# A change to a kernel

A Trainium2 kernel in raw Bass. Each change is traced through the code before it is run; then its result is given, and at the end why.

## The inputs

From the reference program:

~~~python
D_MODEL = 1024
BATCH = 1
SEQ = 512
DEPTH = 1
DEC_BATCH = 8
DEC_SEQ = 4
PAST_LEN = 4096
PAGE_SIZE = 128
CONF_DIM = D_MODEL // 2
CONF_KW = 31
SSM_DINNER = D_MODEL
SSM_HEADDIM = 64
SSM_HEADS = SSM_DINNER // SSM_HEADDIM
SSM_GROUPS = 2
SSM_DSTATE = 128
SSM_KW = 4
SSM_CHUNK = 128
SSM_CONV_DIM = SSM_DINNER + 2 * SSM_GROUPS * SSM_DSTATE
GMLP_DIM = D_MODEL // 2
GMLP_GROUPS = 4
GMLP_CHUNK = 128
D_FF = 2816
FFN_KW = 3
N_BRANCH = 3
EPS = 1e-6
IN_DIM = 2 * CONF_DIM + SSM_DINNER + SSM_CONV_DIM + SSM_HEADS + 2 * GMLP_DIM
kernel_name = "hybrid_conformer_ssd_gmlp_decoder_step"
~~~

The reference program's inputs, by name, type and shape:

~~~text
x_prompt: float32 [1, 512, 1024]
x_sample: float32 [8, 4, 1024]
state_conv_a: float32 [1, 8, 30, 512]
state_ssm: float32 [1, 8, 16, 64, 128]
state_conv_ssm: float32 [1, 8, 3, 1536]
state_conv_ffn: float32 [1, 8, 2, 2816]
norm1_g: float32 [1, 1024]
w_in: float32 [1, 1024, 4624]
w_gate: float32 [1, 1024, 3072]
b_gate: float32 [1, 3072]
conf_conv_w: float32 [1, 31, 512]
conf_conv_b: float32 [1, 512]
conf_ln_g: float32 [1, 512]
conf_ln_b: float32 [1, 512]
conf_w_out: float32 [1, 512, 1024]
ssm_conv_w: float32 [1, 4, 1536]
ssm_conv_b: float32 [1, 1536]
ssm_dt_bias: float32 [1, 16]
ssm_a_log: float32 [1, 16]
ssm_d: float32 [1, 16]
ssm_norm_g: float32 [1, 1024]
ssm_w_out: float32 [1, 1024, 1024]
gmlp_ln_g: float32 [1, 512]
gmlp_ln_b: float32 [1, 512]
gmlp_w_s: float32 [1, 4, 128, 128]
gmlp_b_s: float32 [1, 4, 128]
gmlp_w_out: float32 [1, 512, 1024]
w_o: float32 [1, 1024, 1024]
norm2_g: float32 [1, 1024]
ffn_w_up: float32 [1, 1024, 5632]
ffn_conv_w: float32 [1, 3, 2816]
ffn_conv_b: float32 [1, 2816]
ffn_w_down: float32 [1, 2816, 1024]
final_norm_g: float32 [1024]
~~~

## The kernel

This version passes the check below. Parts that the changes do not touch are left out, as marked.

~~~python
from contextlib import ExitStack
import numpy as np
import concourse.bass as bass
from concourse import mybir
F32 = mybir.dt.float32
F32R = mybir.dt.float32r
ACT = mybir.ActivationFunctionType
ALU = mybir.AluOpType
P = 128
D, SEQ, NB, TS = 1024, 512, 8, 4
SMP = NB * TS
TOK = SEQ + SMP
HALF = TOK // 2
KD = D // P
CONF, CKW = 512, 31
HEADS, HD, STATE, SKW, XBC = 16, 64, 128, 4, 1536
FF, FKW = 2816, 3
NF = FF // P
FFA = 12
FFB = NF - FFA
CH = 128
NCH = SEQ // CH
EPS = 1e-6
SLOTS = 4
WARM = (24, 2, 3, 8)
SAMPLES_AFTER = (0, 0, 0, 1, 1, 2, 2, 2)
H0_BUFS = 4
# ... lines 28 to 34 stand in the diff
ELEM = KD * P
PHASES = [
    ("A", 2, (8, 8, 8, 8), 1),
    ("VU", 2, (8, 8, 8, 8), 1),
    ("X", 3, (8, 8, 8, 8), 1),
    ("G2", 4, (8, 4, 8, 4), 1),
    ("G0", 4, (8, 4, 8, 4), 1),
    ("Z", 2, (8, 8, 8, 8), 1),
    ("G1", 4, (8, 8, 8, 8), 1),
    ("WO", 2, (8, 8, 8, 8), 1),
    ("U1", 6, (8, 8, 8, 8), 1),
    ("D1", 4, (6, 6, 6, 6), 2),
    ("U2", 5, (8, 8, 8, 8), 1),
    ("D2", 4, (5, 5, 5, 5), 2),
]
class Phase:
    def __init__(self, name, quads, kb, per_block, quad0, pair0):
        self.name, self.quads, self.kb, self.per_block = name, quads, kb, per_block
        self.quad0, self.pair0 = quad0, pair0
        self.pairs_per_quad = 2 // per_block
    def pair(self, i, s):
        if self.per_block == 2:
            return i + self.pair0
        return i * 2 + (self.pair0 + s // 2)
    def acc(self, s):
        return s // 2 if self.per_block == 2 else s % 2
def phases():
    out, q, p = {}, 0, 0
    for name, quads, kb, per_block in PHASES:
        out[name] = Phase(name, quads, kb, per_block, q, p)
        q += quads
        p += quads * (2 // per_block)
    return out
PARAM_BLOCKS = [("norm1_g", KD), ("b_gate", 3 * KD), ("conf_w", 4 * CKW), ("conf_b", 4), ("conf_ln_g", 4),
                ("conf_ln_b", 4), ("ssm_w", 12 * SKW), ("ssm_b", 12), ("ssm_g", KD), ("ssm_d", KD),
                ("gmlp_ln_g", 4), ("gmlp_ln_b", 4), ("norm2_g", KD), ("ffn_w", NF * FKW), ("ffn_b", NF),
                ("final_g", KD)]
PARAM_AT, _n = {}, 0
for _name, _k in PARAM_BLOCKS:
    PARAM_AT[_name] = _n
    _n += _k
N_PARAM = _n
def line(k):
    return k - 1 + SEQ + NB * (k - 1 + TS)
def loop(e, lo, hi, body):
    if hi - lo == 1:
        body(lo)
    elif hi > lo:
        with e.Fori(lo, hi) as i:
            body(i)
# ... lines 85 to 94 left out
def build(nc, ins, outs):
    ph = phases()
    order = [x[0] for x in PHASES]
    with ExitStack() as ctx:
# ... lines 99 to 101 left out
        def sem(name):
            if name not in sems:
                sems[name] = ctx.enter_context(nc.semaphore(name))
            return sems[name]
# ... lines 106 to 113 left out
        mixed = sb("mixed", [P, KD, TOK])
        ca = sb("ca", [P, 4, TOK])
        temps = sb("temps", [P, 6, 576])
# ... lines 117 to 131 left out
        with ExitStack() as early:
            part0, part1, part2 = (early.enter_context(nc.sbuf_tensor(f"part{n}", [P, 8 * TOK], F32))
# ... lines 134 to 148 left out
        v_sb = mixed[:, 0:4]
        (line_a,) = carve(part1, (P, 4, line(CKW)))
        vnat, ws_t, bs, ws_s = carve(part2, (P, 5, CONF), (P, 4, CH), (P, 4, CH), (SMP, 4, SMP))
# ... lines 152 to 158 left out
        z_s = vnat[:, 0].rearrange("p (a n) -> p a n", n=SMP)[:, 0:KD]
# ... lines 160 to 168 left out
        def T(r, n=TOK):
            return temps[:, r, 0:n]
        dt_rows = temps[0:HEADS, 5, 0:TOK]
# ... lines 172 to 174 left out
        misc = ctx.enter_context(nc.psum_tensor("misc", [P, 4, 512], F32))
# ... lines 176 to 225 left out
        def split_hi(act, p, i, s):
            n = p.kb[s] * P
            act.wait_ge(w_landed[s], i * 16 + (p.quad0 + 1) * 16)
            act.activation(w_split[:, s, 0, 0:n], w_raw[:, s, 0:n], ACT.Copy).then_inc(w_hi[s], 1)
# ... lines 230 to 324 left out
        def _(sp):
# ... lines 326 to 331 left out
            for j in range(4):
                sp.dma_start(samples(line_a[:, j], CKW - 1 + SEQ, CKW)[:, :, 0:CKW - 1],
# ... lines 334 to 353 left out
            for j in range(4):
                sp.dma_start(outs["conv_a_p"][:, j], line_a[:, j, SEQ:SEQ + CKW - 1]).then_inc(sem("stored_a"), 16)
                sp.dma_start(outs["conv_a_s"][:, j], samples(line_a[:, j], CKW - 1 + SEQ, CKW)[:, :, TS:])\
# ... lines 357 to 402 left out
        def _(pool):
# ... lines 404 to 415 left out
            def history(hist, f, par, k, conv, taps, done):
                wait(pool, conv, f * taps - taps)
                pool.tensor_copy(samples(temps[:, par], k - 1 + SEQ, k)[:, :, 0:k - 1], pick(hist, f)).then_inc(done, 1)
            def tails(tail, f, par, k, done):
                n = k - 1
                dst = pick(tail, f)
                pool.tensor_copy(dst[:, 0:n], temps[:, par, SEQ:SEQ + n]).then_inc(done, 1)
                pool.tensor_copy(dst[:, n:].rearrange("p (b t) -> p b t", b=NB),
                                 samples(temps[:, par], n + SEQ, k)[:, :, TS:]).then_inc(done, 1)
            pool.memset(eps[:, :], EPS).then_inc(sem("eps_set"), 1)
            pool.memset(temps[0:64, 5, 0:TOK], 0.0).then_inc(sem("rows_zero"), 1)
            pool.memset(line_a[:, :, 0:CKW - 1], 0.0).then_inc(sem("zeros_a"), 1)
# ... lines 428 to 438 left out
            pool.memset(temps[:, 0:2, 0:SKW - 1], 0.0).then_inc(sem("zeros_x"), 1)
            def merge(name, n0):
                p = ph[name]
                def work(i, r):
# ... lines 443 to 447 left out
                    pool.tensor_tensor(pick(mixed, j), pick(mixed, j), T(2), ALU.add).then_inc(sem("merged"), 1)
# ... lines 449 to 469 left out
            pool.memset(temps[:, 0:2, 0:FKW - 1], 0.0).then_inc(sem("zeros_f"), 1)
# ... lines 471 to 486 left out
        def _(act):
            def hi_blocks(name, n, src, dst):
                for j in range(n):
                    act.wait_ge(sem(name + "_f32"), j + 1)
                    act.activation(dst(j), src(j), ACT.Copy).then_inc(sem(name + "_hi"), 1)
# ... lines 492 to 508 left out
            split_hi(act, ph["A"], 0, 2)
            split_hi(act, ph["A"], 0, 3)
            def evac_a(i, s):
                if s % 2 == 0:
                    wait(act, acc_free[1], 2 * i + s // 2 - 1)
                    act.activation(halves(T(s // 2)), acc(0), ACT.Sigmoid).then_inc(acc_free[0], 1)
            act_phase(act, "A", evac_a, unroll=True)
            def evac_vu(i, s):
                a = s % 2
                act.activation(halves((v_sb if i == 0 else u_sb)[:, s]), acc(a), ACT.Gelu_apprx_tanh)\
                    .then_inc(acc_free[a], 1)
            act_phase(act, "VU", evac_vu, unroll=True)
            def to_line(a, r, k):
                for n, (src, dst) in enumerate(zip(acc_pieces(a), line_pieces(temps[:, r], k))):
                    ins_ = act.activation(dst, src, ACT.Copy)
                ins_.then_inc(acc_free[a], 1)
            def silu_x(j):
                cv = temps[:, 2 + j % 2]
                act.wait_ge(sem("x_conv"), (SKW - 1) * (j + 1))
                act.activation(xbc[:, j, 0:SEQ], cv[:, 0:SEQ], ACT.Silu, bias=param("ssm_b", j))
                act.activation(xbc[:, j, SEQ:TOK].rearrange("p (b t) -> p b t", b=NB),
                               conv_pieces(cv, SKW)[2], ACT.Silu, bias=param("ssm_b", j)).then_inc(sem("xbc_done"), 1)
            def evac_x(i, s):
                b = 4 * i + s
                wait(act, sem("x_conv"), (SKW - 1) * (b - 1))
                if b < 2:
                    act.wait_ge(acc_free[1], 4)
                act.activation(tail_x[:, b].rearrange("p (g t) -> p g t", g=NB + 1), acc_tails(s % 2, SKW), ACT.Copy)\
                    .then_inc(sem("tail_x"), 1)
                act.activation(samples(temps[:, s % 2], SKW - 1 + SEQ, SKW)[:, :, 0:SKW - 1], hist_x[:, b], ACT.Copy)
                to_line(s % 2, s % 2, SKW)
                act.wait_ge(acc_free[s % 2], ph["X"].pair(i, s) + 1)
                if b < 2:
                    act.wait_ge(sem("zeros_x"), 1)
                n = line(SKW) - SKW + 1
                act.activation(T(2 + s % 2, n), temps[:, s % 2, 0:n], ACT.Copy, scale=param("ssm_w", b * SKW))\
                    .then_inc(sem("x_first"), 1)
            def beside_x(i, s):
                b = 4 * i + s
                if b >= 1:
                    silu_x(b - 1)
                if b == 1:
                    root("gl", CONF)
                if b == 2:
                    act.wait_ge(sem("dt_sum"), 1)
                    act.activation(dt_rows[:, 0:SEQ], misc[0:HEADS, 2], ACT.Copy)
                    act.activation(dt_rows[:, SEQ:TOK], misc[0:HEADS, 1, 0:SMP], ACT.Copy).then_inc(sem("dt_rows"), 1)
                if b == 5:
                    act.wait_ge(sem("dt_abs"), 1)
# ... lines 558 to 569 stand in the diff
            def gmlp_hi(g):
                act.wait_ge(sem("gm_f32"), g + 1)
                act.activation(branch[:, gmlp_at(g)[0]], u_sb[:, g], ACT.Copy).then_inc(sem("gm_hi"), 1)
            act.wait_ge(sem("hist_landed"), 32)
            act_phase(act, "X", evac_x, unroll=True, between=beside_x)
            silu_x(11)
            def evac_branch(name, g, n0):
                def evac(i, s):
                    j = i * 2 + s // 2
                    if s % 2 == 0:
                        if g == 2:
                            wait(act, acc_free[1], ph["G2"].pair0 + j - 1 if j >= 2 else 0)
                        else:
                            wait(act, sem("merged"), j + (n0 - 1))
                        act.activation(halves(T(s // 2)), acc(0), ACT.Sigmoid,
                                       bias=param("b_gate", i * 2 + (8 * g + s // 2))).then_inc(acc_free[0], 1)
                    elif g != 2:
                        wait(act, sem("merged"), j + n0)
                        act.activation(halves(T(2)), acc(1), ACT.Copy).then_inc(acc_free[1], 1)
                return evac
            def beside_g2(i, s):
                if (i, s) == (0, 2):
                    act.wait_ge(sem("to_end_arg"), 2)
                    act.activation(small[:, TO_END], small[:, TO_END], ACT.Exp).then_inc(sem("dec_exp"), 1)
                    act.activation(small[:, DECAY, 0:NCH * HEADS], small[:, TOTAL, 0:NCH * HEADS], ACT.Exp)\
                        .then_inc(sem("dec_exp"), 1)
                if (i, s) == (0, 2):
                    act.wait_ge(sem("a_turned"), 1)
                    act.activation(a_split[0:HEADS, 0:SEQ], misc[0:HEADS, 2], ACT.Copy)
                    act.activation(a_split[0:HEADS, SEQ:TOK], misc[0:HEADS, 3, 256:256 + SMP], ACT.Copy)\
                        .then_inc(sem("a_hi"), 1)
                if (i, s) == (2, 0):
                    root("cf", CONF)
                if (i, s) in ((2, 2), (2, 3)):
                    for j in (2 * s - 4, 2 * s - 3):
                        act.wait_ge(sem("cf_scaled"), j + 1)
                        act.wait_ge(sem("stored_a"), 16 * 8)
                        act.activation(ca[:, j], ca[:, j], ACT.Silu, bias=param("conf_ln_b", j))\
                            .then_inc(sem("cf_f32"), 1)
                        act.wait_ge(sem("cf_f32"), j + 1)
                        act.activation(branch[:, conf_at(j)[0]], ca[:, j], ACT.Copy).then_inc(sem("cf_hi"), 1)
                if i == 3:
                    act.wait_ge(sem("cf_lo"), 4)
                    act.wait_ge(sem("xb_turned"), s + 1)
                    act.activation(bnat[:, s], misc[:, 2, 0:2 * STATE], ACT.Copy).then_inc(sem("bnat"), 1)
            act.wait_ge(sem("xbc_done"), 12)
            p = ph["G2"]
            ev = evac_branch("G2", 2, 0)
            for i in range(p.quads):
# ... lines 619 to 636 left out
            def beside_z(i, s):
                if (i, s) == (0, 1):
                    act.wait_ge(sem("xb_turned"), NCH + 1)
                    act.activation(b_stack[0:32], misc[0:SMP, 2, 0:2 * STATE], ACT.Copy)
                    act.activation(b_stack[32:64], misc[0:SMP, 2, 0:2 * STATE], ACT.Copy).then_inc(sem("bnat"), 1)
                if (i, s) == (0, 2):
                    act.wait_ge(sem("s_diff"), 1)
                    act.activation(temps[0:SMP, 4, 0:512], temps[0:SMP, 4, 0:512], ACT.Exp).then_inc(sem("s_exp"), 1)
                    act.activation(T(5, 512), misc[:, 0], ACT.Exp).then_inc(sem("s_exp"), 1)
                    act.wait_ge(sem("xw"), NCH + 1)
                    act.activation(xw_stack[0:32], xw_s, ACT.Copy)
                    act.activation(xw_stack[64:96], xw_s, ACT.Copy).then_inc(sem("xw_hi"), 1)
# ... lines 649 to 656 left out
            def merged_hi(blocks):
                for j in blocks:
                    act.wait_ge(sem("merged"), 9 + j)
                    act.activation(branch[:, mixed_at(j)[0]], mixed[:, j], ACT.Copy).then_inc(sem("mx_hi"), 1)
# ... lines 661 to 667 left out
            def up(name, f0):
                p = ph[name]
                def quad(i, ahead):
                    for r in range(2):
# ... lines 672 to 684 left out
                        act.activation(pick(branch, i * 2 + r), T(4 + r), ACT.Copy).then_inc(sem("f_hi"), 1)
# ... lines 686 to 699 left out
        def _(pe):
            def channel_sum(src, done):
                for half in range(2):
                    mm = pe.matmul(misc[:, half, 0:HALF], ones, src[:, tokens(half)], start=True, stop=True)
                mm.then_inc(done, 1)
            groups = [(h * HALF + o, n) for h in range(2) for o, n in ((0, P), (P, P), (HALF - P, HALF - 2 * P))]
            def token_sum(src):
                for c, (t0, _) in enumerate(groups):
                    mm = pe.matmul(misc[:, 3, c:c + 1], src[:, t0:t0 + P], ones[:, 0:1], start=True, stop=True)
                mm.then_inc(sem("rms_sum"), 1)
            def keep_warm(n):
                for _ in range(n):
                    pe.matmul(misc[:, 2, 0:P], ones, ident, start=True, stop=True)
            def spread_rms(name):
                pe.wait_ge(sem("rms_inverse"), nth(name))
                for c, (t0, n) in enumerate(groups):
                    at = t0 % HALF + P - n
                    mm = pe.matmul(misc[:, c // 3, at:at + n], rms[:, 1, c:c + 1].to_broadcast([P, P]),
                                   ident[:, P - n:P], start=True, stop=True)
                mm.then_inc(sem("rms_spread"), 1)
            def lo_ready(name, slots=(0,)):
                def ready(s, k):
                    if s == slots[0]:
                        pe.wait_ge(sem(name + ("_lo", "_lo_odd")[k % 2]), k // 2 + 1)
                return ready
            def in_order(name, slots):
                def ready(s, k):
                    if s in slots:
                        pe.wait_ge(sem(name), k + 1 + slots[s])
                return ready
            pe.wait_ge(sem("consts_landed"), 16)
            keep_warm(WARM[0])
            pe.wait_ge(sem("n1_added"), KD - 1)
            token_sum(T(2))
            keep_warm(WARM[1])
            spread_rms("n1")
            keep_warm(WARM[2])
            p = ph["A"]
            pe_quad(pe, p, 0, h_rhs, lo_ready("n1"))
            pe_quad(pe, p, 1, h_rhs)
            def turn_dt():
                pe.wait_ge(sem("dt_rows"), 1)
                for c in range(NCH):
                    pe.transpose(misc[:, 2, c * HEADS:(c + 1) * HEADS], dt_rows[:, c * CH:(c + 1) * CH],
                                 ident[0:HEADS, 0:HEADS])
                pe.transpose(misc[0:SMP, 2, NCH * HEADS:(NCH + 1) * HEADS], dt_rows[:, SEQ:TOK],
                             ident[0:HEADS, 0:HEADS]).then_inc(sem("dt_raw"), 1)
            def turn_vn():
                pe.wait_ge(sem("vn_done"), 4)
                for c in range(NCH):
                    if c == 2:
                        pe.wait_ge(sem("dt_read"), 1)
# ... lines 752 to 757 stand in the diff
                mm.then_inc(sem("v_turned"), 1)
            def mix_tokens(pieces):
                pe.wait_ge(sem("vnat"), NCH + 1)
                pe.wait_ge(sem("ws_masked"), 2)
                for g in pieces:
                    b0 = 2 * (g % 2)
                    if g >= 2:
                        pe.wait_ge(sem("mix_read"), g - 1)
                    for c in range(NCH):
                        pe.matmul(misc[:, b0, c * CH:(c + 1) * CH], vnat[:, c, g * P:(g + 1) * P], ws_t[:, g],
                                  start=True, stop=True)
                    pe.matmul(misc[:, b0 + 1, 0:SMP], vnat[0:SMP, NCH, g * P:(g + 1) * P], ws_s[:, g],
                              start=True, stop=True).then_inc(sem("mix"), 1)
            n4 = NCH * HEADS
            def cumulate():
                pe.wait_ge(sem("adt"), 1)
                pe.wait_ge(sem("mix_read"), 4)
                pe.matmul(misc[:, 3, 0:n4], tri, small[:, ADT, 0:n4], start=True, stop=True)
                pe.matmul(misc[0:SMP, 3, n4:n4 + HEADS], mask_s[:, 0], small[0:SMP, ADT, n4:n4 + HEADS],
                          start=True, stop=True)
                pe.matmul(misc[:, 3, 80:80 + n4], ones, small[:, ADT, 0:n4], start=True, stop=True)
                pe.matmul(misc[0:SMP, 3, 80 + n4:160], mask_s[:, 1], small[0:SMP, ADT, n4:n4 + HEADS],
                          start=True, stop=True).then_inc(sem("cum"), 1)
            def turn_rows():
                pe.wait_ge(sem("to_end_arg"), 2)
                for c in range(NCH):
                    pe.transpose(misc[0:HEADS, 2, c * CH:(c + 1) * CH], small[:, A_CUM, c * HEADS:(c + 1) * HEADS],
                                 ident)
                pe.transpose(misc[0:HEADS, 3, 256:256 + SMP], small[0:SMP, A_CUM, n4:n4 + HEADS],
                             ident[0:SMP, 0:SMP]).then_inc(sem("a_turned"), 1)
            def turn_xb(c):
                if c == 0:
                    pe.wait_ge(sem("cf_scaled"), 4)
                    pe.wait_ge(sem("a_rows"), 1)
                elif c < NCH:
                    pe.wait_ge(sem("xdt"), 2 * c)
                    pe.wait_ge(sem("bnat"), c)
                rows, cols = (P, slice(c * CH, (c + 1) * CH)) if c < NCH else (SMP, slice(SEQ, TOK))
                for j in range(KD):
                    pe.transpose(misc[0:rows, j // 4, (j % 4) * P:(j % 4 + 1) * P], xbc[:, j, cols], ident)
                for g in range(2):
                    mm = pe.transpose(misc[0:rows, 2, g * P:(g + 1) * P], xbc[:, 8 + g, cols], ident)
                mm.then_inc(sem("xb_turned"), 1)
            def chunk_sum(c):
                if c == 0:
                    pe.wait_ge(sem("xdt"), 2 * NCH)
                    pe.wait_ge(sem("bnat"), NCH)
                pe.wait_ge(sem("xw"), c + 1)
                for g in range(2):
# ... lines 807 to 819 left out
            def spread(h):
                if h == 0:
                    pe.wait_ge(sem("cbm"), 2)
                if h >= 2:
                    pe.wait_ge(sem("a_exp"), h - 1)
                pe.matmul(misc[:, h % 2], head_of[0:48, h:h + 1].to_broadcast([48, P]), a_split[0:48, 0:SEQ],
                          start=True, stop=True).then_inc(sem("a_spread"), 1)
            def y_head(h):
                b0, rows = 2 + (h // 2) % 2, slice((h % 2) * HD, (h % 2 + 1) * HD)
                if h == 0:
                    pe.wait_ge(sem("chunk_state"), 2 * NCH)
                if h % 2 == 0 and h >= 4:
                    pe.wait_ge(sem("y_sum"), h // 2 - 1)
                pe.wait_ge(sem("mix_head"), h + 1)
                pe.wait_ge(sem("c_decayed"), h + 1)
                for c in range(NCH):
                    cols = slice(c * CH, (c + 1) * CH)
                    mm = pe.matmul(misc[rows, b0, cols], xdt[:, c, h * HD:(h + 1) * HD], T(4 + h % 2, SEQ)[:, cols],
                                   start=True, stop=(c == 0))
                    if c:
                        mm = pe.matmul(misc[rows, b0, cols], h_chunk[:, c - 1, h * HD:(h + 1) * HD],
                                       c_dec[:, h % 2, cols], start=False, stop=True)
                mm.then_inc(sem("y_head"), 1)
            def project_dt():
                pe.wait_ge(sem("dt_w"), 1)
                for k in range(KD):
                    for n, (wp, xp) in enumerate(((0, 0), (0, 1), (1, 0))):
                        for bank, cols in ((2, slice(0, SEQ)), (1, slice(SEQ, TOK))):
                            mm = pe.matmul(misc[0:HEADS, bank, 0:cols.stop - cols.start], w_dt_split[:, wp, k],
                                           h_split[:, k, xp, cols],
                                           start=(k == 0 and n == 0), stop=(k == KD - 1 and n == 2))
                mm.then_inc(sem("dt_sum"), 1)
            def beside_u(s):
                if s == 1:
                    pe.wait_ge(sem("gl_sum"), 1)
                    channel_sum(T(4), sem("gl_mean"))
            pe_quad(pe, ph["VU"], 0, h_rhs)
            pe_quad(pe, ph["VU"], 1, h_rhs, between=beside_u)
            def beside_x(i):
                def between(s):
                    if (i, s) == (0, 0):
                        pe.wait_ge(sem("gl_sq"), 1)
                        token_sum(T(4))
                    if (i, s) == (0, 1):
                        project_dt()
                    if (i, s) == (0, 3):
                        pe.wait_ge(sem("dt_rows"), 1)
                        spread_rms("gl")
                    if (i, s) == (1, 0):
# ... lines 869 to 874 stand in the diff
                        cumulate()
                return between
            for i in range(ph["X"].quads):
                pe_quad(pe, ph["X"], i, h_rhs, between=beside_x(i))
            def beside_g2(i):
                def between(s):
                    if (i, s) == (0, 1):
                        turn_rows()
                    if (i, s) == (1, 2):
                        pe.wait_ge(sem("cf_sum"), 1)
                        channel_sum(T(4), sem("cf_mean"))
                    if (i, s) == (2, 0):
                        pe.wait_ge(sem("a_rows"), 1)
                        pe.wait_ge(sem("cf_sq"), 1)
                        token_sum(T(4))
                    if (i, s) == (2, 1):
                        spread_rms("cf")
                    if i == 3:
                        turn_xb(s)
                return between
            p = ph["G2"]
            rhs = merge_rhs(gmlp_at)
            for i in range(p.quads):
                pe_quad(pe, p, i, rhs, in_order("gm_lo", {1: 0}) if i == 0 else None, beside_g2(i))
            heads = head_groups()
            def beside_g0(i):
                def between(s):
                    if i == 0:
                        chunk_sum(s)
                    if (i, s) == (1, 0):
                        cb_products()
                    k = 4 * i + s
                    for h in heads[k - 1] if k else ():
                        y_head(h)
                    for h in heads[k]:
                        spread(h)
                return between
            p = ph["G0"]
            rhs = merge_rhs(conf_at)
            for i in range(p.quads):
                pe_quad(pe, p, i, rhs, in_order("cf_lo", {1: 0}) if i == 0 else None, beside_g0(i))
            def turn_samples():
                pe.wait_ge(sem("a_exp"), HEADS)
                pe.wait_ge(sem("y_sum"), 8)
                turn_xb(NCH)
                for g in range(2):
                    mm = pe.matmul(misc[0:SMP, 3, g * SMP:(g + 1) * SMP], xbc[:, 8 + g, SEQ:TOK],
                                   xbc[:, 10 + g, SEQ:TOK], start=True, stop=True)
                mm.then_inc(sem("cb"), 1)
# ... lines 924 to 929 left out
            def y_new_tokens():
                pe.wait_ge(sem("s_mix"), 1)
                pe.wait_ge(sem("b_masked"), 1)
                for h in range(HEADS):
                    rows = slice((h % 2) * HD, (h % 2 + 1) * HD)
                    mm = pe.matmul(misc[rows, 2, 256 + (h // 2) * SMP:256 + (h // 2 + 1) * SMP], xdt_s[:, h * HD:(h + 1) * HD],
                                   temps[0:SMP, 4, h * SMP:(h + 1) * SMP], start=True, stop=True)
# ... lines 937 to 999 left out
        def _(dve):
# ... lines 1001 to 1003 left out
                ins_.then_inc(sem("dve_chain"), 1)
                dve.wait_ge(sem("dve_chain"), chained[0])
# ... lines 1006 to 1018 left out
                dve.reciprocal(rms[:, 1], rms[:, 0]).then_inc(sem("rms_inverse"), 1)
            def rstd(name):
                inverse(name)
                dve.wait_ge(sem("rms_spread"), nth(name))
            dve.wait_ge(sem("rows_zero"), 1)
            link(dve.tensor_copy(a_split[:, :], temps[0:64, 5, 0:TOK]))
            for j in range(1, KD):
                dve.wait_ge(sem("n1_sq"), j + 1)
                if j >= 2:
                    dve.wait_ge(sem("n1_added"), j - 1)
                dve.tensor_tensor(T(2), T(0) if j == 1 else T(2), T(j % 2), ALU.add).then_inc(sem("n1_added"), 1)
            rstd("n1")
            dve.wait_ge(sem("params_landed"), 16)
            def scaled(name):
                return lambda j: dve.scalar_tensor_tensor(out=halves(norm_block(j)), in0=halves(xbc[:, j]),
                                                          scalar=param(name, j), in1=stat, op0=ALU.mult, op1=ALU.mult)
            operand("n1", KD, scaled("norm1_g"), norm_block, h_parts)
            dve.wait_ge(sem("small_landed"), 16 * 6)
            dve.tensor_copy(head_of[:, :], heads_f32[:, :])
            link(dve.tensor_copy(w_dt_split[:, 0], w_dt[:, :, :]))
            dve.tensor_tensor(w_dt_split[:, 1], w_dt[:, :, :], w_dt_split[:, 0].bitcast(F32), ALU.subtract)\
                .then_inc(sem("dt_w"), 1)
            def lo(name, i, s):
                split_lo(dve, ph[name], i, s)
            order_next = {"A": ("VU", 0), "VU": ("X", 0), "X": ("G2", 0)}
            def lo_ahead(name, i, s):
                if i + 1 < ph[name].quads:
                    lo(name, i + 1, s)
                else:
                    lo(*order_next[name], s)
            next_tap = [0, 0, 0, 0]
            tap_at = [0, 0, 0, 0]
            last = [None]
            ready = [0]
            def conf_taps(n):
                for _ in range(n):
                    open_ = [b for b in range(ready[0]) if next_tap[b] < CKW]
                    if not open_:
                        return
                    b = min(open_, key=lambda b: (b == last[0], b // 2, next_tap[b]))
                    t, last[0] = next_tap[b], b
                    next_tap[b] += 1
                    w = param("conf_w", b * CKW + t)
                    src, dst = line_a[:, b, t:t + SEQ], ca[:, b, 0:SEQ]
                    if t == 0:
                        ins_ = dve.tensor_scalar(dst, src, w, param("conf_b", b), ALU.mult, ALU.add)
                    else:
                        dve.wait_ge(sem("dve_chain"), tap_at[b])
                        ins_ = dve.scalar_tensor_tensor(out=dst, in0=src, scalar=w, in1=dst,
                                                        op0=ALU.mult, op1=ALU.add)
                    chained[0] += 1
                    tap_at[b] = chained[0]
                    ins_.then_inc(sem("dve_chain"), 1)
            products = temps[:, 4:6].rearrange("p r n -> p (r n)")[:, 0:SMP * CKW]\
                .rearrange("p (b t k) -> p b t k", b=NB, t=TS)
            def conf_samples(b):
                ln = samples(line_a[:, b], CKW - 1 + SEQ, CKW)
                w = params[:, PARAM_AT["conf_w"] + b * CKW:PARAM_AT["conf_w"] + (b + 1) * CKW]
                for t in range(TS):
                    ins_ = dve.tensor_tensor(products[:, :, t], ln[:, :, t:t + CKW],
                                             w.unsqueeze(1).to_broadcast([P, NB, CKW]), ALU.mult)
                link(ins_)
                new = ca[:, b, SEQ:TOK]
                link(dve.tensor_reduce(new.rearrange("p (b t) -> p b t", b=NB), products, mybir.AxisListType.X,
                                       ALU.add))
                chained[0] += 1
                dve.tensor_scalar(new, new, param("conf_b", b), None, ALU.add).then_inc(sem("dve_chain"), 1)
            dve.wait_ge(sem("zeros_a"), 1)
            dve.wait_ge(sem("hist_a_landed"), 64)
            for b in range(4):
                lo_ahead("A", b // 2, 2 * (b % 2))
                conf_taps(TAPS_A[0])
                dve.wait_ge(acc_full[1], b + 1)
                dve.wait_ge(acc_free[0], b + 1)
                for src, sig, dst in zip(acc_pieces(1), [T(b % 2)[:, 0:HALF], T(b % 2)[:, HALF:SEQ],
                                                         T(b % 2)[:, SEQ:].rearrange("p (b t) -> p b t", b=NB)],
                                         line_pieces(line_a[:, b], CKW)):
                    ins_ = dve.tensor_tensor(dst, src, sig, ALU.mult)
                ins_.then_inc(acc_free[1], 1)
                dve.wait_ge(acc_free[1], b + 1)
                ready[0] = b + 1
                lo_ahead("A", b // 2, 2 * (b % 2) + 1)
                conf_taps(TAPS_A[1])
            for s in range(SLOTS):
                lo_ahead("VU", 0, s)
                conf_taps(TAPS_V)
            def mask_mixes():
                dve.wait_ge(sem("gmlp_landed"), 16 * GMLP_LOADS)
                dve.tensor_tensor(ws_t, ws_t, tri.unsqueeze(1).to_broadcast([P, 4, CH]), ALU.mult)\
                    .then_inc(sem("ws_masked"), 1)
                dve.tensor_tensor(ws_s, ws_s, mask_s[:, 0].unsqueeze(1).to_broadcast([SMP, 4, SMP]), ALU.mult)\
                    .then_inc(sem("ws_masked"), 1)
            def x_conv(f):
                par, n = f % 2, line(SKW) - SKW + 1
                dve.wait_ge(sem("x_first"), f + 1)
                cv = T(2 + par, n)
                for t in range(1, SKW):
                    src, w = temps[:, par, t:t + n], param("ssm_w", f * SKW + t)
                    if t > 1:
                        conf_taps(1)
                        dve.wait_ge(sem("x_conv"), f * (SKW - 1) + t - 1)
                    dve.scalar_tensor_tensor(out=cv, in0=src, scalar=w, in1=cv, op0=ALU.mult, op1=ALU.add)\
                        .then_inc(sem("x_conv"), 1)
                lo_ahead("X", f // 4, f % 4)
            def four_sum(src, done):
                link(dve.tensor_tensor(T(4), src[:, 0], src[:, 1], ALU.add))
# ... lines 1125 to 1151 left out
                dve.memset(small[:, X_DT], 0.0).then_inc(sem("dve_chain"), 1)
                dve.wait_ge(sem("dve_chain"), chained[0])
# ... lines 1154 to 1180 left out
                                         op0=ALU.mult, op1=ALU.mult).then_inc(sem("adt"), 1)
            def gmlp_lo(g):
                dve.wait_ge(sem("gm_hi"), g + 1)
                dve.tensor_tensor(branch[:, gmlp_at(g)[1]], u_sb[:, g], branch[:, gmlp_at(g)[0]].bitcast(F32),
                                  ALU.subtract).then_inc(sem("gm_lo"), 1)
            def gmlp_mixed(g):
                b0 = 2 * (g % 2)
                dve.wait_ge(sem("mix"), g + 1)
                wait(dve, sem("gm_f32"), g)
                dve.tensor_tensor(T(4, SEQ).rearrange("p (c t) -> p c t", c=NCH),
                                  misc[:, b0].rearrange("p (c t) -> p c t", c=NCH),
                                  bs[:, g].unsqueeze(1).to_broadcast([P, NCH, CH]), ALU.add)
                dve.tensor_tensor(temps[:, 4, SEQ:TOK].rearrange("p (b t) -> p b t", b=NB),
                                  misc[:, b0 + 1, 0:SMP].rearrange("p (b t) -> p b t", b=NB),
                                  bs[:, g, 0:TS].unsqueeze(1).to_broadcast([P, NB, TS]), ALU.add)\
                    .then_inc(sem("mix_read"), 1)
                dve.wait_ge(sem("mix_read"), g + 1)
                dve.tensor_tensor(u_sb[:, g], u_sb[:, g], T(4), ALU.mult).then_inc(sem("gm_f32"), 1)
            def read_sums():
                dve.wait_ge(sem("cum"), 1)
                dve.tensor_copy(small[:, A_CUM, 0:n4], misc[:, 3, 0:n4])
                dve.tensor_copy(small[0:SMP, A_CUM, n4:], misc[0:SMP, 3, n4:n4 + HEADS])
                dve.tensor_copy(small[:, TOTAL, 0:n4], misc[:, 3, 80:80 + n4])
                link(dve.tensor_copy(small[0:SMP, TOTAL, n4:], misc[0:SMP, 3, 80 + n4:160]))
                chained[0] += 1
                dve.memset(small[:, TO_END, n4:], 0.0).then_inc(sem("dve_chain"), 1)
                dve.tensor_tensor(small[:, TO_END, 0:n4], small[:, TOTAL, 0:n4], small[:, A_CUM, 0:n4], ALU.subtract)\
                    .then_inc(sem("to_end_arg"), 1)
                dve.wait_ge(sem("dve_chain"), chained[0])
                dve.tensor_tensor(small[0:SMP, TO_END, n4:], small[0:SMP, TOTAL, n4:], small[0:SMP, A_CUM, n4:],
                                  ALU.subtract).then_inc(sem("to_end_arg"), 1)
            def split_rows():
                dve.wait_ge(sem("a_hi"), 1)
                dve.tensor_tensor(a_split[32:48, 0:SEQ], misc[0:HEADS, 2], a_split[0:HEADS, 0:SEQ].bitcast(F32),
                                  ALU.subtract)
                dve.tensor_tensor(a_split[32:48, SEQ:TOK], misc[0:HEADS, 3, 256:256 + SMP],
                                  a_split[0:HEADS, SEQ:TOK].bitcast(F32),
                                  ALU.subtract).then_inc(sem("a_rows"), 1)
            for s in range(SLOTS):
                lo_ahead("VU", 1, s)
                conf_taps(TAPS_U[s])
                if s == 0:
                    dve.wait_ge(acc_free[0], 6)
                    dve.wait_ge(acc_free[1], 6)
                    four_sum(v_sb, sem("gl_sum"))
                if s == 2:
                    center(v_sb, "gl")
            for f in range(12):
                x_conv(f)
# ... lines 1230 to 1238 stand in the diff
                    scale(v_sb, "gl", "gmlp_ln_g", sem("vn_scaled"))
                    dve.wait_ge(sem("vn_scaled"), 4)
                    for j in range(4):
                        dve.tensor_scalar(v_sb[:, j], v_sb[:, j], param("gmlp_ln_b", j), None, ALU.add)\
                            .then_inc(sem("vn_done"), 1)
# ... lines 1244 to 1256 stand in the diff
            def merge_first(j):
                p = ph["G2"]
                dve.wait_ge(acc_free[0], p.pair0 + j + 1)
                dve.wait_ge(acc_full[1], p.pair0 + j + 1)
                if j == 0:
                    dve.wait_ge(sem("v_turned"), NCH + 1)
                    dve.wait_ge(sem("stored_v"), 16)
                dve.tensor_tensor(halves(mixed[:, j]), acc(1), halves(T(j % 2)), ALU.mult).then_inc(acc_free[1], 1)
            def g2_slot(i, s):
                if s % 2:
                    merge_first(2 * i + s // 2)
                if i + 1 < ph["G2"].quads:
                    lo("G2", i + 1, s)
            read_sums()
            for i in range(2):
                for s in range(SLOTS):
                    g2_slot(i, s)
                    if (i, s) == (0, 3):
                        split_rows()
                    if (i, s) == (1, 1):
                        conf_taps(4 * CKW)
                        dve.wait_ge(sem("dve_chain"), chained[0])
                        four_sum(ca, sem("cf_sum"))
                    elif (i, s) == (1, 3):
                        center(ca, "cf")
                    else:
                        conf_taps(TAPS_G2)
            g2_slot(2, 0)
            inverse("cf")
            g2_slot(2, 1)
            scale(ca, "cf", "conf_ln_g", sem("cf_scaled"))
            g2_slot(2, 2)
            dve.wait_ge(sem("stored_a"), 16 * 8)
            def conf_lo(j):
                dve.wait_ge(sem("cf_hi"), j + 1)
                dve.tensor_tensor(branch[:, conf_at(j)[1]], ca[:, j], branch[:, conf_at(j)[0]].bitcast(F32),
                                  ALU.subtract).then_inc(sem("cf_lo"), 1)
            conf_lo(0)
            conf_lo(1)
            g2_slot(2, 3)
            conf_lo(2)
            conf_lo(3)
            def x_times_dt(c):
                rows = P if c < NCH else SMP
                dve.wait_ge(sem("xb_turned"), c + 1)
                for r in range(2):
                    dst = (xdt[:, c] if c < NCH else xdt_s)[:, r * 512:(r + 1) * 512]
                    dve.tensor_tensor(dst.rearrange("p (h d) -> p h d", h=8),
                                      misc[0:rows, r].rearrange("p (h d) -> p h d", h=8),
# ... lines 1306 to 1375 left out
            def y_times_z(b):
# ... lines 1377 to 1379 left out
                dve.tensor_copy(z_s[:, b], temps[:, b % 2, SEQ:TOK]).then_inc(sem("yz"), 1)
# ... lines 1381 to 1388 left out
            def sample_decays():
                mixs = temps[0:SMP, 4, 0:512]
# ... lines 1391 to 1440 left out
            for r in range(2):
                rows = slice(r * HD, (r + 1) * HD)
                ins_ = dve.tensor_tensor(ys[rows].rearrange("p (j i) -> p j i", j=KD),
                                         misc[rows, 2, 0:KD * SMP].rearrange("p (j i) -> p j i", j=KD),
                                         temps[rows, 5, 0:512].rearrange("p (j r i) -> p j r i", j=KD, r=2)[:, :, r],
# ... lines 1446 to 1456 left out
            for n in (4, 2, 1):
                dst = ys[:, 0:n * SMP] if n > 1 else temps[:, 2, SEQ:TOK]
# ... lines 1459 to 1474 left out
            for j in range(KD):
                dve.wait_ge(sem("mx_hi"), j + 1)
                dve.tensor_tensor(branch[:, mixed_at(j)[1]], mixed[:, j], branch[:, mixed_at(j)[0]].bitcast(F32),
# ... lines 1478 to 1489 left out
            def up(name, f0):
                p = ph[name]
                def quad(i):
                    for r in range(2):
# ... lines 1494 to 1498 left out
                        for t in range(FKW):
                            src, w = temps[:, r, t:t + n_out], param("ffn_w", i * (2 * FKW) + ((f0 + r) * FKW + t))
# ... lines 1501 to 1509 left out
                        for src, sil, dst in zip(acc_pieces(1), conv_pieces(temps[:, 2 + r], FKW),
# ... lines 1511 to 1544 left out
def kernel(**inputs):
# ... lines 1546 to 1598 left out
    shapes = {
        "y": (P, KD, TOK), "conv_a_p": (P, 4, CKW - 1), "conv_a_s": (P, 4, NB, CKW - 1),
# ... lines 1601 to 1625 left out
~~~

## The check

Each version is built for the chip and then run in the instruction-level simulator with its race detector on. The run must end, and the outputs must be finite and agree with the reference within bounds. A version can fail by a data race, a semaphore race, a deadlock, NaN or inf, wrong values, a read of memory that it has not written, or a refusal by the build. The simulator fills memory that was never written with NaN and refuses most reads of bytes that still belong to an earlier tile.

## Change 1, to the kernel above

~~~diff
--- before.py
+++ after.py
@@ -28,7 +28,7 @@
 TAPS_A = (7, 7)
 TAPS_V = 6
 TAPS_U = (3, 7, 0, 2)
-TAPS_X = (4, 4, 4, 4, 2, 3, 2, 4, 4, 2, 2, 4)
+TAPS_X = (5, 2, 5, 1, 2, 1, 2, 2, 1, 2, 3, 3)
 TAPS_G2 = 3
 GMLP_LOADS = 2 + NB
 HEADS_AFTER = (0, 0, 0, 0, 0, 1, 1, 2, 1, 2, 1, 2, 2, 1, 2, 1)
@@ -558,12 +558,12 @@
                     act.activation(small[:, EXPN], small[:, ABS], ACT.Exp, scale=-1.0).then_inc(sem("dt_exp"), 1)
                     act.activation(bias_rows[:, 1], bias_rows[:, 1], ACT.Exp).then_inc(sem("dt_exp"), 1)
                 if b == 6:
-                    for c in range(NCH + 1):
+                    for c in range(NCH):
                         act.wait_ge(sem("v_turned"), c + 1)
-                        if c < NCH:
-                            act.activation(vnat[:, c], misc[:, c], ACT.Copy).then_inc(sem("vnat"), 1)
-                        else:
-                            act.activation(vnat[0:SMP, c], misc[0:SMP, 0], ACT.Copy).then_inc(sem("vnat"), 1)
+                        act.activation(vnat[:, c], misc[:, c], ACT.Copy).then_inc(sem("vnat"), 1)
+                if b == 7:
+                    act.wait_ge(sem("v_turned"), NCH + 1)
+                    act.activation(vnat[0:SMP, NCH], misc[0:SMP, 0], ACT.Copy).then_inc(sem("vnat"), 1)
                 if b >= 10:
                     gmlp_hi(2 * (b - 10))
                     gmlp_hi(2 * (b - 10) + 1)
@@ -752,6 +752,7 @@
                     for j in range(4):
                         mm = pe.transpose(misc[:, c, j * P:(j + 1) * P], v_sb[:, j, c * CH:(c + 1) * CH], ident)
                     mm.then_inc(sem("v_turned"), 1)
+            def turn_vn_samples():
                 pe.wait_ge(sem("vnat"), 1)
                 for j in range(4):
                     mm = pe.transpose(misc[0:SMP, 0, j * P:(j + 1) * P], v_sb[:, j, SEQ:TOK], ident)
@@ -869,6 +870,8 @@
                         turn_dt()
                     if (i, s) == (1, 2):
                         turn_vn()
+                    if (i, s) == (1, 3):
+                        turn_vn_samples()
                     if i == 2 and s < 2:
                         mix_tokens((0, 1) if s == 0 else (2, 3))
                     if (i, s) == (2, 3):
@@ -1230,9 +1233,8 @@
                 conf_taps(TAPS_X[f])
                 if f == 2:
                     inverse("gl")
-                if f in (7, 8):
-                    conf_samples(2 * f - 14)
-                    conf_samples(2 * f - 13)
+                if f in (1, 3, 5, 7):
+                    conf_samples(f // 2)
                 if f == 3:
                     mask_mixes()
                 if f == 4:
@@ -1244,13 +1246,14 @@
                     dt_read()
                 if f == 6:
                     softplus()
-                if f == 9:
+                if f == 8:
                     gmlp_mixed(0)
                     gmlp_mixed(1)
+                if f == 9:
+                    gmlp_mixed(2)
+                    gmlp_mixed(3)
                 if f == 10:
-                    gmlp_mixed(2)
                     gmlp_lo(0)
-                    gmlp_mixed(3)
                     gmlp_lo(1)
             gmlp_lo(2)
             gmlp_lo(3)
~~~

### Trace

**Step 1: the hunks in order.**
- H1: `TAPS_X` changes from a sum of 39 to a sum of 29. It sets the number of DVE `conf_taps` per x block (`ca`, `line_a`, `dve_chain`).
- H2: ACT `vnat` copies. Chunks 0..3 stay at b == 6. The samples copy (misc bank 0 to `vnat[0:SMP, NCH]`) moves to b == 7. Semaphores `v_turned`, `vnat`.
- H3: PE samples transposes become `turn_vn_samples` (misc bank 0).
- H4: it is called at X (1, 3).
- H5: DVE `conf_samples` moves from f = 7, 8 (two each) to f = 1, 3, 5, 7 (branch f//2). It touches `products` in temps rows 4 and 5, `ca[:, b, SEQ:TOK]` and `line_a`.
- H6: `gmlp_mixed(0, 1)` moves to f = 8 and `(2, 3)` to f = 9. `gmlp_lo(0, 1)` stays at f = 10. Touches T(4), misc, `mix`, `mix_read`, `gm_f32`.

**Step 2: H1.** Can any tap be lost? Four blocks need 4·31 = 124 taps. G2 (1, 1) still runs `conf_taps(4 * CKW)`, which picks up everything open. Each tap after the first waits on `tap_at[b]`. The lower sum only moves ten taps later, so the count closes.

**Step 3: H2 to H4, counts.** `turn_vn` increments `v_turned` once per chunk, 4 in all, and the samples increment makes 5. ACT at b = 6 waits for 1..4 and raises `vnat` to 4. PE at (1, 3) waits for `vnat` >= 1 before it overwrites bank 0, and the chunk 0 copy of that bank raises that count. ACT at b = 7 waits for `NCH + 1` = 5, then raises `vnat` to 5. `mix_tokens` at (2, 0) waits for `NCH + 1` = 5. The wait that protects bank 0 moved with its transposes.

Could this cycle? PE (1, 3) needs ACT b = 6, which needs `turn_vn` at (1, 2), earlier on PE. ACT b = 7 also runs `silu_x(6)`, which needs `x_conv` >= 21, produced by DVE f = 6. None of those needs `vnat` 5, so no cycle appears in the printed lines.

**Step 4: H6.** `gmlp_mixed(0)` at f = 8 waits for `mix` >= 1 and the next call for 2. PE supplies both at (2, 0), from `vnat` 5 (ACT b = 7) and `ws_masked` 2 (DVE f = 3). At (2, 1), piece 2 waits for `mix_read` >= 1 and piece 3 for 2, both given at f = 8. DVE f = 9 then waits for `mix` 3 and 4. `cumulate` at (2, 3) needs `mix_read` 4, given at f = 9. ACT `gmlp_hi` starts at b = 10 and needs `gm_f32` up to 4, all done by f = 9. The order holds.

**Step 5: H5, bytes of the scratch.** `products` flattens `temps[:, 4:6]` and takes 0:SMP * CKW = 32·31 = 992 elements. A row has 576, so this covers all of row 4 and columns 0..415 of row 5, on all 128 partitions. The other user of row 5 is `dt_rows = temps[0:HEADS, 5, 0:TOK]`: partitions 0..15, columns 0..543. The overlap is partitions 0..15, columns 0..415. Row 4 is also T(4), the source of `token_sum(T(4))`.

**Step 6: row 4 at f = 1.** Does `conf_samples(0)` overwrite T(4) while PE still reads the squares? PE issues that `token_sum` at X (0, 0). DVE at f = 1 has passed `wait_ge(sem("x_first"), 2)`, raised by ACT after evacuating block 1. PE finishes the matmuls of block 1 after the sum from (0, 0), because the Trainium skill's page on TensorE states that matmuls start and complete in program order. The body of `act_phase` is not printed, but `evac_x` reads an accumulator that this block fills. Row 4 is therefore protected.

**Step 7: row 5 at f = 1.** Can ACT write `dt_rows` while `conf_samples(0)` uses row 5?
- ACT at b = 2 runs `silu_x(1)`, which waits for `x_conv` >= 3·2 = 6, then waits for `dt_sum` >= 1, and copies misc bank 2 into `dt_rows[:, 0:SEQ]`.
- DVE raises `x_conv` to 6 inside `x_conv(1)`. Then come `lo_ahead`, two taps, and only then `conf_samples(0)`: four product writes and a `tensor_reduce` that reads them.
- `dt_sum` comes from `project_dt` at PE (0, 1), which waits for `dt_w`, set long before.

The increments made by `conf_samples` go to `dve_chain`, on which no printed ACT or PE line waits. `inverse("gl")` at f = 2 follows later on DVE, and its products are used by PE at (0, 3). ACT's write and DVE's writes and read have no edge between them.

**Step 8: row 5 at f = 3.** `conf_samples(1)` runs after `x_conv(3)`, which waits for `x_first` >= 4, from ACT's evacuation of b = 3. That lies after the b = 2 write of `dt_rows`, so the values are already in row 5. Their reader is `turn_dt`, called by PE at (1, 0), which waits only for `dt_rows` >= 1.

Does DVE wait for that read? The `lo_ahead("X", 0, 3)` before it splits slot 3 of quad 1, and it follows PE only through slot 3 of quad 0, which PE finishes before (1, 0). `rms_sum`, which lies behind `inverse("gl")` at f = 2, comes from (0, 0). `dt_raw`, the increment on the last transpose, is not waited for by any printed DVE line before f = 4. `inverse` and `conf_taps` name no such semaphore in print. So DVE overwrites partitions 0..15 of row 5 with products of all 31 taps, while PE may be reading them or has not read them yet.

In the version before, the first `conf_samples` came at f = 7, after the `dt_read()` call that precedes `softplus()` at f = 6. That position was what kept row 5 free, and the move drops it.

**Step 9: the later calls.** At f = 5 and f = 7 `turn_dt` has probably been consumed, since the f = 4 lines and `dt_read` handle it. The lines are partly left out and nothing more rests on them. `line_a` is ready for all four branches from phase A (`ready[0] = 4`) and `hist_a_landed` >= 64. T(4) for `gmlp_mixed` at f = 8 follows a linked reduce of f = 7 on the same engine, so that reuse is ordered.

**Step 10: weighing.** The bank 0 split, the tap counts and the gMLP move hold. The moved `conf_samples` does not: its scratch includes the bytes of `dt_rows`, unordered against ACT's write (f = 1) and PE's transposes (f = 3). Timing would also tend to give wrong dt values, but a missing order is what the race detector meets first, at the f = 1 or f = 3 pair. The forecast is a data race on temps row 5.

Verdict before the run: it fails with a data race (chance of passing: 4 in 100).

### Result

The version failed with a data race.

~~~text
RaceCondition: Single-core race (core 0)
WRITE(temps) without proper synchronization with prior op READ(temps) which is DVE instruction #175, but this WRITE is only synchronized with DVE instructions through #167.
Prior Instruction I-8367 : DVE TensorReduce wait:S[dve_chain]>=107 out=[dt.float32@ca_set+512:[[2176, 128], [1, 32]]] in=[dt.float32@temps_set+2304:[[3456, 128], [31, 32], [1, 31]]] op=AluOpType.add axis=AxisListType.X  update:S[dve_chain]++1
Current Instruction I-1290 : ACT Activation wait:S[dt_sum]>=1 out=[dt.float32@temps_set+2880:[[3456, 16], [1, 512]]] in=[dt.float32@misc_set+1024:[[2048, 16], [1, 512]], 0, 1, 0] func=ActivationFunctionType.Copy 
~~~

## Trying a fix

Steps 7 and 8 found this. DVE #175 is the reduce over `products` from 2304; ACT's write at 2880 is `dt_rows`, ordered only after #167. The repair must start all four calls after `dt_read()` at f = 4, which likely waits for `dt_raw`.

~~~diff
--- before.py
+++ after.py
@@ -1234,6 +1234,6 @@
                 if f == 2:
                     inverse("gl")
-                if f in (1, 3, 5, 7):
-                    conf_samples(f // 2)
+                if f in (5, 6, 7, 8):
+                    conf_samples(f - 5)
                 if f == 3:
                     mask_mixes()
~~~

Every use of `products` now follows `dt_read()`, so ACT's write and PE's transposes should both lie before it. Branches 0 to 3 still run once each, one per block, and the linked reduce at f = 8 ends before `gmlp_mixed(0)` writes T(4). `chained[0]` follows the new order by itself. The risk is a left-out user of rows 4 or 5 around `softplus()`, or a `dt_read` that orders less than its place suggests. A pass is likely. Chance of passing: 85 in 100.

The patched version passed the check.

The run bears out the placement: at f = 5 to 8 no race is reported. That orders the same accesses, so it cures the fault; it gives up the early calls at f = 1 and 3. "The repair must start all four calls after `dt_read()`" is too strong: scratch on other free bytes would also do. "Steps 7 and 8 found this" is also too wide: the pair in the message is step 7's alone. That `dt_read()` waits for `dt_raw` was a guess at left-out lines. For the pair in the message the printed waits are enough: at f = 5 DVE has passed `x_first` >= 6, which ACT raises after its write of `dt_rows` at b = 2. The patched version was not run on a chip.

## Why change 1 failed

The rule comes from the message: a write needs a semaphore path from another engine's earlier read of the same bytes. `dve_chain` gives ACT none. Before the change, the calls at f = 7 and 8 stood after `dt_read()`, and that place, which also lies behind the `x_first` waits that follow ACT's write at b = 2, protected these bytes. A chip would be exposed too: the Trainium skill's overview says engines run in parallel and unsynchronized access is a real hazard. Products or dt values could be overwritten (not run).

The trace in hindsight. The forecast was right, and step 7 decided it. Step 5 is false in "The other user of row 5 is `dt_rows`": the printed code also has `pool.memset(temps[0:64, 5, 0:TOK], 0.0)`, `T(5, 512)` and `T(4 + h % 2, SEQ)`; none of them changes the finding. Step 2 is false in "The lower sum only moves ten taps later": the printed calls make 85 taps before X and two more inside each `x_conv`, so all 124 are issued by f = 7 in the first kernel and by f = 8 in the changed one, and G2 has none left to pick up; its conclusion that no tap is lost stands. Step 8's second hazard, products over `dt_rows` before `turn_dt` reads them, is not named by the message (likely, not run alone); the patched version likely lacks it, since its first call follows `dt_read()`. Steps 3, 6 and 8 lean on the unprinted bodies of `act_phase`, `pe_quad` and `split_lo`; step 9's "has probably been consumed" is a guess.

To carry over. When a call using shared SBUF scratch is moved, compute the scratch's full extent in rows and columns, list the accesses to those bytes, its own engine's included, that the new position may meet, and check that semaphore waits or explicit drains, with what follows from them, order every pair in which at least one access is a write.
